# A change to a kernel

A Trainium2 kernel in raw Bass. Each change is traced through the code before it is run; then its result is given, and at the end why.

## The inputs

From the reference program:

~~~python
D_MODEL = 1024
BATCH = 1
SEQ = 256
DEPTH = 2
CHUNK = 64
Q_BLOCK = 128
EPS = 1e-6
POOL_WIDTH = D_MODEL // 4
POOL_WINDOWS = (2, 4, 8, 16)
POOL_GROUPS = len(POOL_WINDOWS)
POOL_GROUP_DIM = POOL_WIDTH // POOL_GROUPS
FOX_HEAD_DIM = 64
FOX_WIDTH = D_MODEL - POOL_WIDTH
FOX_HEADS = FOX_WIDTH // FOX_HEAD_DIM
SB_WIDTH = D_MODEL // 2
SB_HEAD_DIM = 64
SB_HEADS = SB_WIDTH // SB_HEAD_DIM
MLSTM_WIDTH = D_MODEL - SB_WIDTH
MLSTM_HEADS = 4
MLSTM_HEAD_DIM = MLSTM_WIDTH // MLSTM_HEADS
CONV_WIDTH = 4
D_FF = 7 * D_MODEL // 2
N_EXPERTS = 8
TOP_K = 2
EXPERT_ROWS = 128
EVEN_IN = POOL_WIDTH + 3 * FOX_WIDTH + FOX_HEADS
ODD_IN = 3 * SB_WIDTH + 4 * MLSTM_WIDTH + 2 * MLSTM_HEADS
kernel_name = 'hybrid_pool_fox_stickbreak_mlstm_moe_trunk'
F32 = jnp.float32
_drawn_inputs = setup_inputs
def setup_inputs(seed: int = 0) -> dict:
    key = jax.random.key(seed)
    ks = jax.random.split(key, 24)
    n_even = (DEPTH + 1) // 2
    n_odd = DEPTH // 2
    def dense(k, shape, fan_in):
        return jax.random.normal(k, shape, F32) * fan_in ** -0.5
    def gain(k, shape):
        return 1.0 + 0.1 * jax.random.normal(k, shape, F32)
    return {
        'x': jax.random.normal(ks[0], (BATCH, SEQ, D_MODEL), F32),
        'norm_mix_g': gain(ks[1], (DEPTH, D_MODEL)),
        'norm_ffn_g': gain(ks[2], (DEPTH, D_MODEL)),
        'norm_final_g': gain(ks[3], (D_MODEL,)),
        'ev_w_in': dense(ks[4], (n_even, D_MODEL, EVEN_IN), D_MODEL),
        'ev_b_forget': jax.random.uniform(ks[5], (n_even, FOX_HEADS), F32, 1.0, 6.0),
        'ev_pool_w': dense(ks[6], (n_even, POOL_GROUPS, POOL_GROUP_DIM, POOL_GROUP_DIM), POOL_GROUP_DIM),
        'ev_pool_scale': gain(ks[7], (n_even, POOL_WIDTH)),
        'ev_w_out': dense(ks[8], (n_even, D_MODEL, D_MODEL), D_MODEL),
        'ffn_w_gate': dense(ks[9], (n_even, D_MODEL, D_FF), D_MODEL),
        'ffn_w_up': dense(ks[10], (n_even, D_MODEL, D_FF), D_MODEL),
        'ffn_w_down': dense(ks[11], (n_even, D_FF, D_MODEL), D_FF),
        'od_w_in': dense(ks[12], (n_odd, D_MODEL, ODD_IN), D_MODEL),
        'od_b_igate': 0.1 * jax.random.normal(ks[13], (n_odd, MLSTM_HEADS), F32),
        'od_b_fgate': jax.random.uniform(ks[14], (n_odd, MLSTM_HEADS), F32, 3.0, 6.0),
        'od_conv_w': dense(ks[15], (n_odd, CONV_WIDTH, 2 * MLSTM_WIDTH), CONV_WIDTH),
        'od_head_norm_g': gain(ks[16], (n_odd, MLSTM_HEADS, MLSTM_HEAD_DIM)),
        'od_w_out': dense(ks[17], (n_odd, D_MODEL, D_MODEL), D_MODEL),
        'moe_w_router': dense(ks[18], (n_odd, D_MODEL, N_EXPERTS), D_MODEL),
        'moe_w_gate': dense(ks[19], (n_odd, N_EXPERTS, D_MODEL, D_FF), D_MODEL),
        'moe_w_up': dense(ks[20], (n_odd, N_EXPERTS, D_MODEL, D_FF), D_MODEL),
        'moe_w_down': dense(ks[21], (n_odd, N_EXPERTS, D_FF, D_MODEL), D_FF),
    }
def setup_inputs(seed=0):
    import zlib
    import numpy as np
    out = dict(_drawn_inputs(seed))
    spreads = {}
    factors = {'od_b_igate': 200.0}
    for name, (base, spread) in spreads.items():
        noise = np.random.default_rng([zlib.crc32(name.encode()), seed]).standard_normal(out[name].shape)
        drawn = base * np.exp(spread * noise) if base else spread * noise
        out[name] = __import__('jax').numpy.asarray(drawn.astype(out[name].dtype))
    for name, factor in factors.items():
        out[name] = (out[name] * factor).astype(out[name].dtype)
    return out
~~~

## The kernel

This version passes the check below. Parts that the changes do not touch are left out, as marked.

~~~python
from contextlib import ExitStack
import numpy as np
import concourse.bass as bass
from concourse import mybir
F32 = mybir.dt.float32
F32R = mybir.dt.float32r
I32 = mybir.dt.int32
ALU = mybir.AluOpType
ACT = mybir.ActivationFunctionType
AX = mybir.AxisListType.X
P = 128
SEQ = 256
T = SEQ // P
DM = 1024
DK = DM // P
# ... lines 16 to 18 left out
HD = 64
# ... lines 20 to 36 left out
SPLITS = 3
# ... lines 38 to 40 left out
WO_PIECES = 4
FFN_PIECES = 6 * NCH
N_WO0 = EVEN_PIECES
N_FFN = N_WO0 + WO_PIECES
# ... lines 45 to 94 left out
    ti, to = np.meshgrid(np.arange(SEQ), np.arange(SEQ), indexing="ij")
# ... lines 96 to 106 left out
    def fill(self, name, bank, signals=1):
        self.count[bank] += 1
        self.signals[bank] += signals
        self.uses[name] = (bank, self.count[bank], self.signals[bank])
# ... lines 111 to 144 left out
FFN_ORDER = []
for _c in range(NCH + 1):
    if _c < NCH:
        FFN_ORDER += [("g", _c, 0), ("u", _c, 0), ("g", _c, 1), ("u", _c, 1)]
    if _c:
        FFN_ORDER += [("d", _c - 1, 0), ("d", _c - 1, 1)]
def ends_a_fill(key):
# ... lines 152 to 158 stand in the diff
EXPERT_PIECES = len(EXPERT_ORDER)
assert EXPERT_PIECES == 2 * FULLS
def piece_size(key):
    kind, part, _ = key
    return PIECE if kind == "d" else PARTS[part][1]
def ends_a_product(key):
    kind, part, k = key
    if kind == "d":
# ... lines 167 to 183 left out
    before = (turn - 1) % TURNS
# ... lines 185 to 187 left out
DN = DM // NQ
# ... lines 189 to 193 left out
def plan_banks():
    banks = Banks()
# ... lines 196 to 216 left out
            if n == POOL_AT:
                banks.fill(("pool", g2), 4 + g2)
            if n == POOL_AT + 1:
                banks.fill(("poolmix", g2), 4 + g2)
    for t in range(T):
        for nh in range(2):
            banks.fill(("wout", 0, 2 * t + nh), 6 - 2 * t + nh)
# ... lines 224 to 230 stand in the diff
    banks.fill("mgate_rows", 5)
    banks.fill("mgate", 4)
    for n in range(len(ODD_JOBS)):
        banks.fill(("odd", n), 6 + n % 2)
        if n == ODD_SUMS_AFTER:
            banks.fill("mcum", 2)
        if n in ODD_ROWS_AFTER:
# ... lines 238 to 269 left out
    before = list(banks.count), list(banks.signals)
# ... lines 271 to 282 left out
def build_trunk(nc, x_d, w, cst_d, out_d):
    uses, bank_fills_per_item, bank_signals_per_item = plan_banks()
    with ExitStack() as ctx:
        def sb(name, shape, dt=F32):
            return ctx.enter_context(nc.sbuf_tensor(name, shape, dt))
        def sem(name):
            return ctx.enter_context(nc.semaphore(name))
# ... lines 290 to 299 left out
        def ps(use):
            return bank[uses[use][0]][:, :]
        def filled(use, item=0):
            b, _, n = uses[use]
            return s_filled[b], n + item * bank_signals_per_item[b]
        def drained(use, item=0):
            b, n, _ = uses[use]
            return s_drained[b], n + item * bank_fills_per_item[b]
        def fill_sem(use):
            return s_filled[uses[use][0]]
        def drain_sem(use):
            return s_drained[uses[use][0]]
        def open_bank(pe, use, item=0):
            b, n, _ = uses[use]
            if n > 1:
                pe.wait_ge(s_drained[b], n - 1 + item * bank_fills_per_item[b])
        raw = sb("raw", [P, RAW, PIECE])
        ring_at = nc.sbuf_base - RAW * PIECE * 4
        high = sb("high", [P, SPLITS, PIECE], F32R)
        low = sb("low", [P, SPLITS, PIECE], F32R)
        mix_h = sb("mix_h", [P, DK, SEQ], F32R)
        mix_h_at = nc.sbuf_base - DK * SEQ * 4
        mix_l = sb("mix_l", [P, DK, SEQ], F32R)
        assert nc.sbuf_base == ring_at + RING * 4
        ring = nc.alloc_sbuf_tensor_at("ring", [P, RING], F32, offset=ring_at)
        x = sb("x", [P, T, DM])
        hn = sb("hn", [P, T, DM])
        ht_h = sb("ht_h", [P, DK, SEQ], F32R)
        ht_at = nc.sbuf_base - DK * SEQ * 4
        ht_l = sb("ht_l", [P, DK, SEQ], F32R)
        cst = sb("cst", [P, C_BAND])
        g_row = sb("g_row", [P, DM])
        vec_rows = sb("vec_rows", [V_ALL, P])
        vec = sb("vec", [P, V_ALL])
        few_rows = sb("few_rows", [16, SEQ])
        w_small = sb("w_small", [P, DK, S_ALL])
        ws_h = sb("ws_h", [P, DK, S_ALL], F32R)
        ws_l = sb("ws_l", [P, DK, S_ALL], F32R)
        b_fgate = sb("b_fgate", [P, FOX_H])
        b_mgate = sb("b_mgate", [P, 2 * ML_H])
        ssq = sb("ssq", [P, 5, T, 2])
        inv_ms = sb("inv_ms", [P, 5, T])
        rstd = sb("rstd", [P, 5, T])
        unread = sb("unread", [P, T])
        route_i = sb("route_i", [1, 16], I32)
        s_cols = sb("s_cols", [P, S_COLS])
        arena = sb("arena", [P, ARENA])
        arena_at = nc.sbuf_base - ARENA * 4
        f_act_h = nc.alloc_sbuf_tensor_at("f_act_h", [P, 8, SEQ], F32R, offset=arena_at)
# ... lines 349 to 354 stand in the diff
        mq_in = nc.alloc_sbuf_tensor_at("mq_in", [P, 4, SEQ], F32, offset=mix_h_at + 4 * SEQ * 4)
        taken = [0, 0]
        def view(region, at, *shape):
            size = int(np.prod(shape))
            v = region[:, at:at + size]
            if len(shape) == 2:
                return v.rearrange("p (a b) -> p a b", a=shape[0])
            if len(shape) == 3:
# ... lines 363 to 375 left out
        frow = nc.alloc_sbuf_tensor_at("frow", [P, 384], F32R, offset=frow_at)
        fsel = nc.alloc_sbuf_tensor_at("fsel", [P, FOX_H], F32R, offset=frow_at + 4 * 384)
        fmask = nc.alloc_sbuf_tensor_at("fmask", [P, 384], F32R, offset=frow_at + 4 * (384 + 16))
        ident_r = nc.alloc_sbuf_tensor_at("ident_r", [P, P], F32R, offset=frow_at + 4 * (2 * 384 + 16))
        assert frow_at + 4 * (2 * 384 + 16 + P) <= arena_at + 4 * ARENA
        _, f_silu, f_v = layout(arena, (16, SEQ), (2, SEQ), (2, SEQ))
# ... lines 382 to 391 left out
        sgt = nc.alloc_sbuf_tensor_at("sgt", [P, NG, SEQ], F32R, offset=arena_at + 4 * (
# ... lines 393 to 431 left out
        fact_ready = sem("fact_ready")
# ... lines 433 to 444 left out
        hn_ready = sem("hn_ready")
        dve_step = sem("dve_step")
        act_step = sem("act_step")
        fu_ready = sem("fu_ready")
        fln_ready = sem("fln_ready")
        flf_ready = sem("flf_ready")
        frow_high = sem("frow_high")
# ... lines 452 to 458 stand in the diff
        mv_ones = sem("mv_ones")
        conv_ready = sem("conv_ready")
        conv_silu = sem("conv_silu")
        mr_ready = sem("mr_ready")
        mem_ready = sem("mem_ready")
        sbl_ready = sem("sbl_ready")
        sbsp_ready = sem("sbsp_ready")
# ... lines 466 to 486 left out
        def piece(buf, n, rows):
            return buf[:, raw_slot(n) if buf is raw else n % SPLITS, :].rearrange("p (k f) -> p k f", k=rows)
# ... lines 489 to 510 left out
        def product(key):
            kind, part, _ = key
# ... lines 513 to 525 left out
        def make_high(act, n):
            act.wait_ge(*raw_landed(n))
            if n == 0:
                for i in range(2):
                    nc.scalar.activation(first_halves(high)[i], first_halves(raw)[i], ACT.Copy).then_inc(high_ready, 1)
                return
            if n >= SPLITS:
                act.wait_ge(*used(n - SPLITS))
            nc.scalar.activation(high[:, n % SPLITS, :], raw[:, raw_slot(n), :], ACT.Copy).then_inc(high_ready, 1)
# ... lines 535 to 538 left out
        def first_high(act, i):
            act.wait_ge(*raw_landed(0))
            nc.scalar.activation(first_halves(high)[i], first_halves(raw)[i], ACT.Copy).then_inc(high_ready, 1)
# ... lines 542 to 556 left out
        def job_target(job):
# ... lines 558 to 560 left out
            cols = slice(idx * SEQ, (idx + 1) * SEQ)
# ... lines 562 to 577 left out
        def _(sp):
# ... lines 579 to 594 left out
            def expert_piece(wt, j):
                kind, part, k = EXPERT_ORDER[j]
# ... lines 597 to 658 left out
            for t in range(T):
                for half in range(2):
                    cols = slice(half * 512, half * 512 + 512)
# ... lines 662 to 665 left out
        def _(pe):
# ... lines 667 to 680 left out
            def mm3(out, l_high, l_low, r_high, r_low, start, stop):
                mm(out, l_high, r_high, start=start, stop=False)
                mm(out, l_high, r_low, start=False, stop=False)
                return mm(out, l_low, r_high, start=False, stop=stop)
            def project(stage, n, jobs, base):
# ... lines 686 to 689 left out
                wh, wl = piece(high, base + n, DK), piece(low, base + n, DK)
# ... lines 691 to 703 left out
                last.then_inc(fill_sem(use), 1)
            def small_projection(use, col, width, j):
# ... lines 706 to 713 left out
                last.then_inc(fill_sem(rows), 1)
            def small_columns(use, width):
# ... lines 716 to 720 left out
                last.then_inc(fill_sem(use), 1)
            def prefix_sums(use, src, width):
# ... lines 723 to 725 left out
                mm(ps(use)[:, width:2 * width], u_inc, src[:, 1, :], start=False,
                   stop=True).then_inc(fill_sem(use), 1)
            def output_piece(layer, base, j, tiles=(0, 1)):
                output_quarters(layer, base, j, range(2 * tiles[0], 2 * tiles[-1] + 2))
            def output_quarters(layer, base, j, quarters):
                pe.wait_ge(*split_done(base + j))
                wh, wl = piece(high, base + j, 2), piece(low, base + j, 2)
                for n in quarters:
                    t, cols = n // 2, slice(n % 2 * 512, n % 2 * 512 + 512)
# ... lines 735 to 741 left out
                    if j == WO_PIECES - 1:
                        last.then_inc(fill_sem(use), 1)
# ... lines 744 to 747 left out
            def pool_windows(g2):
                use = ("pool", g2)
                open_bank(pe, use)
                for g in range(2):
                    grp = 2 * g2 + g
                    o = ps(use)[g * HD:(g + 1) * HD, :]
                    cols = slice(grp * HD, (grp + 1) * HD)
# ... lines 755 to 757 left out
                last.then_inc(fill_sem(use), 1)
            def pool_mix(g2):
                use = ("poolmix", g2)
                open_bank(pe, use)
                mm(ps(use)[:, 0:SEQ], pool_w[:, g2, :], pooled[:, g2, :], start=True, stop=True).then_inc(
                    fill_sem(use), 1)
            def pair_values(use, h, v, weights):
                open_bank(pe, use)
                outs = [ps(use)[i * HD:(i + 1) * HD, 0:SEQ] for i in range(2)]
                cols = [slice((h + i) * HD, (h + i + 1) * HD) for i in range(2)]
                for i in range(2):
                    mm(outs[i], v[:, 0, cols[i]], weights[i][:, 0:SEQ], start=True, stop=False)
                for i in range(2):
                    mm(outs[i][:, P:SEQ], v[:, 1, cols[i]], weights[i][:, SEQ:384], start=False, stop=True).then_inc(
                        fill_sem(use), 1)
            def head_rows(h):
                return slice((h % 2) * HD, (h % 2 + 1) * HD)
            def forget_rows():
                open_bank(pe, "frows")
                mm(ps("frows")[:, 0:SEQ], fnlf[:, 0, :], u_inc_ones, start=True, stop=False)
                mm(ps("frows")[:, P:SEQ], fnlf[:, 1, :], u_inc, start=False, stop=True).then_inc(fill_sem("frows"), 1)
            def fox_scores(h):
# ... lines 780 to 797 left out
                for a in pair:
                    rows = head_rows(a)
                    mm(ps(("fox_s", a))[:, P:384], fq[rows, a // 2, P:SEQ], fk[rows, a // 2, :], start=False,
                       stop=True).then_inc(fill_sem(("fox_s", a)), 1)
            def fox_turn(h):
# ... lines 803 to 807 left out
                last.then_inc(fill_sem(use), 1)
# ... lines 809 to 816 left out
            for n in range(EVEN_STEPS):
# ... lines 818 to 822 left out
                if n == 1:
                    pe.wait_ge(vec_loaded, 16 * 4)
                    open_bank(pe, "vectors")
                    nc.tensor.transpose(ps("vectors")[:, 0:V_ALL], vec_rows[:, :], ident[0:V_ALL, 0:V_ALL]).then_inc(
                        fill_sem("vectors"), 1)
# ... lines 828 to 846 left out
                    pe.wait_ge(*drained(("even", POOL_JOB)))
                    for g2 in range(2):
                        pool_windows(g2)
                if n == POOL_AT + 1:
                    for g2 in range(2):
                        pe.wait_ge(*drained(("pool", g2)))
                        pool_mix(g2)
            for t in range(T):
# ... lines 855 to 874 stand in the diff
                pe.wait_ge(fact_ready, 4 * c + 2 * h + 2)
                for q in quarters:
                    t, cols = q // 2, slice(q % 2 * 512, q % 2 * 512 + 512)
                    if c == 0 and h == 0:
                        open_bank(pe, ("fdown", q))
                    for k in range(2):
                        a = (c % 2) * 4 + 2 * h + k
                        last = mm3(ps(("fdown", q)), f_act_h[:, a, t * P:(t + 1) * P], f_act_l[:, a, t * P:(t + 1) * P],
                                   wh[:, k, cols], wl[:, k, cols], c == 0 and h == 0 and k == 0,
                                   c == NCH - 1 and h == 1 and k == 1)
                    if c == NCH - 1 and h == 1:
                        last.then_inc(fill_sem(("fdown", q)), 1)
                return last
            for j, key in enumerate(FFN_ORDER[:-2]):
                kind, c, h = key
                pe.wait_ge(*split_done(N_FFN + j))
                last = ffn_down(N_FFN + j, c, h) if kind == "d" else ffn_gate_up(N_FFN + j, kind, c, h)
                if key in FFN_COUNTED:
                    last.then_inc(ffn_piece_used, 1)
            for t in range(T):
                for j in range(FFN_PIECES - 2, FFN_PIECES):
                    pe.wait_ge(*split_done(N_FFN + j))
                    last = ffn_down(N_FFN + j, *FFN_ORDER[j][1:], range(2 * t, 2 * t + 2))
# ... lines 898 to 901 left out
            def gate_rows(h):
                use = ("mrow", h)
                open_bank(pe, use)
# ... lines 905 to 910 left out
                last.then_inc(fill_sem(use), 1)
            def rows_to_columns():
                open_bank(pe, "mr")
# ... lines 914 to 918 left out
                last.then_inc(fill_sem("mr"), 1)
            def stick_scores(g):
# ... lines 921 to 928 left out
                for a in pair:
                    rows = head_rows(a)
                    mm(ps(("sb_z", a))[:, SEQ:384], sk[rows, a // 2, P:SEQ], sq[rows, a // 2, P:SEQ], start=True,
                       stop=True).then_inc(fill_sem(("sb_z", a)), 1)
            def stick_later(a):
# ... lines 934 to 939 left out
                mm(ps(use)[:, SEQ:384], l_str, sp_h[:, SEQ:384], start=True, stop=True).then_inc(fill_sem(use), 1)
# ... lines 941 to 945 left out
            def ml_scores(h):
# ... lines 947 to 951 left out
                mm(ps(use)[:, SEQ:384], mqk[:, 4 + h, P:SEQ], mqk[:, h, P:SEQ], start=True, stop=True).then_inc(
                    fill_sem(use), 1)
            def ml_values(h):
# ... lines 955 to 964 left out
                mm(o[:, 1, :], wt[:, SEQ:384], mv[:, ML_H + h, :], start=False, stop=True).then_inc(fill_sem(use), 1)
# ... lines 966 to 994 left out
            for h in range(ML_H):
# ... lines 996 to 1000 left out
                last.then_inc(fill_sem(use), 1)
# ... lines 1002 to 1008 left out
            def turned_rows(t):
                for half in range(2):
# ... lines 1011 to 1016 left out
                    last.then_inc(fill_sem(use), 1)
            def partial_logits(t):
                use = ("rparts", t)
                open_bank(pe, use)
                for half in range(2):
                    pe.wait_ge(*drained(("xt", t, half)))
                    for q in range(NQ):
# ... lines 1024 to 1026 left out
                        if half:
                            ins.then_inc(fill_sem(use), 1)
# ... lines 1029 to 1038 left out
            last.then_inc(fill_sem("router"), 1)
# ... lines 1040 to 1050 left out
            def expert_gate_up(j, item):
                key = EXPERT_ORDER[j]
                kind, part, k = key
# ... lines 1054 to 1097 left out
            def gather(half, k):
# ... lines 1099 to 1111 left out
                last.then_inc(fill_sem(use), 1)
            def combine(item):
# ... lines 1114 to 1117 left out
                for t in range(T):
                    for r in range(NG):
                        for part in (y_h, y_l):
                            first, final = r == 0 and part is y_h, r == NG - 1 and part is y_l
                            for q in range(NQ):
# ... lines 1123 to 1128 left out
                                if t == T - 1 and final:
                                    last.then_inc(fill_sem(use), 1)
            def expert_item(item, first=False):
                for j, key in enumerate(EXPERT_ORDER):
                    kind, part, k = key
# ... lines 1134 to 1186 left out
        def _(act):
# ... lines 1188 to 1192 left out
            def mix_high_part(chunk, use, scale=1.0):
                act.wait_ge(*filled(use))
                fn(mix_h[:, chunk, :], ps(use)[:, 0:SEQ], ACT.Copy, scale=scale).then_inc(mix_high, 1)
            def squares(j, added=None):
                if added is not None:
                    fn(unread[:, :], inv_ms[:, j - 1, :], ACT.Sqrt)
                for t in range(T):
                    if j == 0:
                        fn(hn[:, t, :], x[:, t, :], ACT.Square, accum_out=ssq[:, j, t, 0:1]).then_inc(ssq_ready, 1)
                    else:
                        for half in range(2):
# ... lines 1204 to 1207 left out
                            cols = slice(half * 512, half * 512 + 512)
# ... lines 1209 to 1212 left out
            def norm_banks(j, first=0, last=4):
                for i in range(first, last):
                    act.wait_ge(*filled(("norm", j, i)))
                    fn(ht_h[:, 2 * i:2 * i + 2, :], ps(("norm", j, i)).rearrange("p (k c) -> p k c", k=2),
                       ACT.Copy).then_inc(ht_high, 1)
# ... lines 1218 to 1230 left out
            fn(ws_h[:, :, :], w_small[:, :, :], ACT.Copy).then_inc(ws_high, 1)
            def fox_exp(h):
# ... lines 1233 to 1235 left out
                fn(fp[:, h % 4, P:384], ps(use)[:, P:384], ACT.Exp, bias=fmax[:, h, 1:2],
                   accum_out=fsum[:, h, 1:2]).then_inc(drain_sem(use), 1)
            def fox_turned(h):
                use = ("fox_pt", h)
                act.wait_ge(*filled(use))
                fn(fpt[:, h % 4, :], ps(use)[:, 0:384], ACT.Copy).then_inc(drain_sem(use), 1)
            for n in range(EVEN_STEPS):
# ... lines 1243 to 1249 left out
                if n % 2 and n < len(EVEN_JOBS):
                    act.wait_ge(*filled(("even", n)))
                    dst, scale, shape = job_target(EVEN_JOBS[n])
                    fn(dst, shape(ps(("even", n))), ACT.Copy, scale=scale).then_inc(drain_sem(("even", n)), 1)
                if n == EVEN_STEPS - 2:
                    fox_turned(FOX_TURNS[n] + 1)
                high_parts(n + SPLITS)
                if n == EVEN_SUMS_AFTER:
                    act.wait_ge(*filled("frows"))
                    fn(frow[:, 0:P], ps("frows")[:, 0:P], ACT.Copy)
                    fn(frow[:, P:384], ps("frows")[:, 0:SEQ], ACT.Copy).then_inc(frow_high, 1)
                    act.wait_ge(cst_loaded, 16)
                    fn(ident_r[:, :], ident, ACT.Copy)
                    fn(fmask[:, 0:P], cst[:, C_CM + P:C_CM + 2 * P], ACT.Copy)
                    fn(fmask[:, P:384], cst[:, C_CM:C_CM + 2 * P], ACT.Copy).then_inc(fmask_ready, 1)
                if n in FOX_TURNS and n < EVEN_STEPS - 2:
                    fox_turned(FOX_TURNS[n] + 1)
                if n in FOX_SCORES:
                    for i in range(2):
                        fox_exp(FOX_SCORES[n] + i)
# ... lines 1270 to 1291 stand in the diff
                        act_high_pair(c, h)
            high_parts(N_ODD)
            squares(2, ("fdown",))
            norm_banks(2)
            high_parts(N_ODD + 1, 2)
            log_of_1_plus_exp(me, mu_ready, 1, mln_ready)
            def stick_logs(g):
                for a in (g, g + 1):
# ... lines 1300 to 1319 left out
            for n in range(len(ODD_JOBS)):
                if n not in DVE_ODD_JOBS:
                    act.wait_ge(*filled(("odd", n)))
                    dst, scale, shape = job_target(ODD_JOBS[n])
                    func = ACT.Sigmoid if ODD_JOBS[n][1] == "mo" else ACT.Copy
                    fn(dst, shape(ps(("odd", n))), func, scale=scale).then_inc(drain_sem(("odd", n)), 1)
# ... lines 1326 to 1329 left out
                high_parts(N_ODD + n + SPLITS)
                if n in SB_LATER:
                    stick_weights(SB_LATER[n])
                if n == SILU_AT:
                    act.wait_ge(conv_ready, 8)
                    for half in range(2):
                        v = mqk[:, 4 * half:4 * half + 4, :]
                        fn(v, v, ACT.Silu).then_inc(conv_silu, 1)
# ... lines 1338 to 1353 left out
            def squares_of_router(t, half):
                act.wait_ge(*drained(("wout", 1, 2 * t + half)))
                cols = slice(half * 512, half * 512 + 512)
                fn(hn[:, t, cols], x[:, t, cols], ACT.Square, accum_out=ssq[:, 3, t, half:half + 1]).then_inc(
                    ssq_ready, 1)
            def scaled_high(t, cols):
                fn(hn_h[:, t, cols], x[:, t, cols], ACT.Copy, scale=rstd[:, 3, t:t + 1]).then_inc(hn_high, 1)
# ... lines 1361 to 1371 left out
            fn(xt[:, 0, 0:4, :].rearrange("p k c -> p (k c)"), ps(("xt", 0, 0)), ACT.Copy).then_inc(
                drain_sem(("xt", 0, 0)), 1)
            squares_of_router(1, 1)
            for t in range(T):
                act.wait_ge(*filled(("rparts", t)))
                fn(xt_parts[:, t, :], ps(("rparts", t))[:, 0:P], ACT.Copy).then_inc(drain_sem(("rparts", t)), 1)
# ... lines 1378 to 1383 left out
            def gathered_rows(half, k):
                use = ("gather", half, k)
                act.wait_ge(*filled(use))
                fn(xg_all[:, half * FIRST_ITEMS:(half + 1) * FIRST_ITEMS, k, :],
                   ps(use)[:, 0:GATHERED].rearrange("p (i s) -> p i s", i=FIRST_ITEMS), ACT.Copy,
                   scale=vec[:, V_GAIN + k:V_GAIN + k + 1]).then_inc(drain_sem(use), 1)
            def gate_silu(part, item):
                for r in range(NG):
# ... lines 1392 to 1395 left out
                    fn(m_silu[:, r, 0:WIDTHS[part]], ps(use)[:, 0:WIDTHS[part]], ACT.Silu).then_inc(drain_sem(use), 1)
            def expert_item(item, first=False):
# ... lines 1398 to 1401 left out
                for half in range(2):
# ... lines 1403 to 1405 left out
                    fn(sgt[:, 2 * half:2 * half + rows, :],
                       ps(use)[:, 0:rows * SEQ].rearrange("p (r c) -> p r c", r=rows), ACT.Copy).then_inc(
                           drain_sem(use), 1)
                gate_silu(1, item)
                for r in DOWN_ORDER:
                    use = ("md", r)
                    act.wait_ge(*filled(use, item))
                    fn(y_h[:, r, :], ps(use)[:, 0:DN], ACT.Copy).then_inc(y_high, 1)
# ... lines 1414 to 1426 left out
        def _(pool):
# ... lines 1428 to 1450 left out
            def mask_diagonals(v, mask, s):
                blocks = v.rearrange("p (b c) -> p b c", b=3)[:, 0:3:2, :]
                nc.gpsimd.tensor_tensor(blocks, blocks, mask[:, None, :].to_broadcast([P, 2, P]),
                                        ALU.mult).then_inc(s, 1)
# ... lines 1455 to 1470 left out
        def _(dve):
# ... lines 1472 to 1483 left out
            def norm_rows(j, t):
                norm_factor(j, t)
                dve.wait_ge(g_loaded, 16 * (j + 1))
                for half in range(2):
                    cols = slice(half * 512, half * 512 + 512)
                    V.scalar_tensor_tensor(hn[:, t, cols], x[:, t, cols], rstd[:, j, t:t + 1], g_row[:, cols], ALU.mult,
                                           ALU.mult).then_inc(hn_ready, 1)
            def norm_banks(j, first=0, last=4):
                for i in range(first, last):
                    dve.wait_ge(ht_high, 4 * j + i + 1)
                    V.tensor_tensor(ht_l[:, 2 * i:2 * i + 2, :], ps(("norm", j, i)).rearrange("p (k c) -> p k c", k=2),
                                    ht_h[:, 2 * i:2 * i + 2, :].bitcast(F32), ALU.subtract).then_inc(
                                        drain_sem(("norm", j, i)), 1)
            def copy_rows(use, width):
                rows = use + "_rows"
                dve.wait_ge(*filled(rows))
                V.tensor_copy(few_rows[0:width, :], ps(rows)[0:width, 0:SEQ]).then_inc(drain_sem(rows), 1)
            def low_parts(first, count=1):
                for n in range(first, first + count):
                    make_low(dve, n)
            def mix_low_part(chunk, use, number, scale=1.0):
                if number:
                    dve.wait_ge(mix_high, number)
                V.scalar_tensor_tensor(mix_l[:, chunk, :], ps(use)[:, 0:SEQ], scale, mix_h[:, chunk, :].bitcast(F32),
                                       ALU.mult, ALU.subtract).then_inc(drain_sem(use), 1)
            def drain_job(stage, jobs, n):
                dve.wait_ge(*filled((stage, n)))
                dst, scale, shape = job_target(jobs[n])
                V.tensor_scalar(dst, shape(ps((stage, n))), scale, None, ALU.mult).then_inc(
                    drain_sem((stage, n)), 1)
            def add_and_norm(j, added):
                for t in range(T):
                    for nh in range(2):
# ... lines 1517 to 1519 left out
                        V.tensor_tensor(quarter, quarter, ps(use), ALU.add).then_inc(drain_sem(use), 1)
# ... lines 1521 to 1524 left out
            def scale_router():
                dve.wait_ge(gate_w_loaded, 48)
                steps.done(V.memset(w_router, 0.0))
                V.tensor_tensor(w_router[:, :, 0:NE], w_small[:, :, S_R:S_R + NE],
                                vec[:, V_GAIN:V_GAIN + DK, None].to_broadcast([P, DK, NE]), ALU.mult).then_inc(
# ... lines 1530 to 1542 left out
            def forget_gates():
                dve.wait_ge(bias_loaded, 48)
                dve.wait_ge(*filled("fgate"))
                V.tensor_tensor(fu, ps("fgate")[:, 0:T * FOX_H].rearrange("p (t h) -> p t h", t=T),
                                row_bias(b_fgate, FOX_H), ALU.add).then_inc(drain_sem("fgate"), 1)
                dve.wait_ge(*drained("fgate"))
                V.scalar_tensor_tensor(fe, fu, -1.0, fu, ALU.mult, ALU.min).then_inc(fu_ready, 1)
# ... lines 1550 to 1554 left out
                V.tensor_scalar(fnlf.rearrange("p t (q i) -> p t q i", q=NQ)[:, :, :, 0:FOX_H],
                                flf[:, :, None, :].to_broadcast([P, T, NQ, FOX_H]), -1.0, None, ALU.mult).then_inc(
# ... lines 1557 to 1562 left out
            def fox_scaled(h):
# ... lines 1564 to 1567 left out
                V.tensor_scalar(buf[:, P:384], buf[:, P:384], finv[:, h, 1:2], None, ALU.mult).then_inc(fprob_ready, 1)
            for n in range(EVEN_STEPS):
# ... lines 1570 to 1577 left out
                if n == 1:
                    dve.wait_ge(*filled("vectors"))
                    V.tensor_copy(vec[:, :], ps("vectors")[:, 0:V_ALL]).then_inc(drain_sem("vectors"), 1)
# ... lines 1581 to 1587 left out
                for g2 in range(2):
                    if n == POOL_AT:
                        dve.wait_ge(*filled(("pool", g2)))
                        V.tensor_copy(pooled[:, g2, :], ps(("pool", g2))[:, 0:SEQ]).then_inc(
                            drain_sem(("pool", g2)), 1)
                low_parts(n + SPLITS)
                if n == EVEN_SUMS_AFTER:
                    dve.wait_ge(frow_high, 1)
                    for p0 in (GRP, 3 * GRP):
                        rows = slice(p0, p0 + GRP)
                        for cols, src in ((slice(0, P), slice(0, P)), (slice(P, 384), slice(0, SEQ))):
                            last = V.tensor_tensor(frow[rows, cols], ps("frows")[rows, src],
                                                   frow[rows, cols].bitcast(F32), ALU.subtract)
                    last.then_inc(drain_sem("frows"), 1)
                for g2 in range(2):
                    if n == POOL_AT + 1:
                        dve.wait_ge(*filled(("poolmix", g2)))
                        scale = vec[:, V_POOL + g2:V_POOL + g2 + 1]
                        steps.done(V.tensor_scalar(mix_h[:, g2, :], ps(("poolmix", g2))[:, 0:SEQ], scale, None,
                                                   ALU.mult))
# ... lines 1608 to 1621 stand in the diff
                    dve.wait_ge(fact_high, 4 * c + j + 1)
# ... lines 1623 to 1632 stand in the diff
            low_parts(N_ODD)
            add_and_norm(2, ("fdown",))
            copy_rows("mgate", 2 * ML_H)
            low_parts(N_ODD + 1, 2)
            dve.wait_ge(*filled("mgate"))
            V.tensor_tensor(mu, ps("mgate")[:, 0:T * 2 * ML_H].rearrange("p (t h) -> p t h", t=T),
                            row_bias(b_mgate, 2 * ML_H), ALU.add).then_inc(drain_sem("mgate"), 1)
            dve.wait_ge(*drained("mgate"))
            V.scalar_tensor_tensor(me, mu[:, :, ML_H:], -1.0, mu[:, :, ML_H:], ALU.mult, ALU.min).then_inc(mu_ready, 1)
            dve.wait_ge(mln_ready, 1)
            V.scalar_tensor_tensor(ml_lf, mu[:, :, ML_H:], 0.0, me, ALU.min, ALU.subtract).then_inc(mlf_ready, 1)
            def gate_columns():
                dve.wait_ge(*filled("mcum"))
                V.tensor_copy(m_rn_f, ps("mcum")[:, 0:T * ML_H].rearrange("p (t h) -> p t h", t=T)).then_inc(
                    drain_sem("mcum"), 1)
                dve.wait_ge(*drained("mcum"))
                steps.done(V.tensor_tensor(m_an, mu[:, :, 0:ML_H], m_rn_f, ALU.subtract))
            def gate_rows(h):
# ... lines 1651 to 1653 left out
                V.tensor_tensor(ml_f[:, 1, :], ps(use)[:, SEQ:2 * SEQ], ml_f[:, 0, :], ALU.subtract).then_inc(
                    drain_sem(use), 1)
# ... lines 1656 to 1658 left out
                V.scalar_tensor_tensor(ml_r[:, h, :], ml_r[:, h, :], -1.0, ml_f[:, 0, :], ALU.mult,
                                       ALU.min).then_inc(mr_ready, 1)
                dve.wait_ge(mr_ready, h + 1)
            def conv_chunk(k):
# ... lines 1663 to 1666 left out
                n = steps.mark(V.tensor_scalar(dst, src, tap(TAPS - 1), None, ALU.mult))
                for d in range(1, TAPS):
                    steps.wait(n)
                    ins = V.scalar_tensor_tensor(dst[:, d:], src[:, 0:SEQ - d], tap(TAPS - 1 - d), dst[:, d:],
                                                 ALU.mult, ALU.add)
# ... lines 1672 to 1675 left out
            def stick_parts(g):
                for a in (g, g + 1):
# ... lines 1678 to 1680 left out
                    V.scalar_tensor_tensor(sb_sp[:, a % 3, :], z, 0.0, sb_l[:, a % 2, :], ALU.max,
                                           ALU.add).then_inc(sbsp_ready, 1)
                    V.scalar_tensor_tensor(sb_w[:, a % 4, :], z, 0.0, sb_l[:, a % 2, :], ALU.min,
                                           ALU.subtract).then_inc(drain_sem(use), 1)
            def stick_later(g):
                for a in (g, g + 1):
# ... lines 1687 to 1690 left out
                    V.tensor_tensor(buf, buf, ps(use)[:, 0:384], ALU.subtract).then_inc(drain_sem(use), 1)
# ... lines 1692 to 1695 left out
            def ml_weighted(h):
# ... lines 1697 to 1699 left out
                V.scalar_tensor_tensor(ml_w[:, h % 4, :], ml_e[h], P ** -0.5, ps(use)[:, 0:384], ALU.mult,
                                       ALU.mult).then_inc(drain_sem(use), 1)
            def ml_divided(g):
# ... lines 1703 to 1713 left out
                last.then_inc(drain_sem(use), 1)
            for n in range(len(ODD_JOBS)):
# ... lines 1716 to 1733 left out
                if n == ROWS_TURNED_AT:
                    dve.wait_ge(*filled("mr"))
                    V.tensor_tensor(m_em, ps("mr")[:, 0:T * ML_H].rearrange("p (t h) -> p t h", t=T), m_rn_f,
                                    ALU.subtract).then_inc(drain_sem("mr"), 1)
# ... lines 1738 to 1755 left out
            for t in range(T):
# ... lines 1757 to 1759 left out
                V.tensor_tensor(ml_h[:, t, :], ml_h[:, t, :], ml_o[:, t, :], ALU.mult).then_inc(md_ready, 1)
# ... lines 1761 to 1783 left out
            def add_output(t, nh):
# ... lines 1785 to 1787 left out
                V.tensor_tensor(quarter, quarter, ps(use), ALU.add).then_inc(drain_sem(use), 1)
            def turned_part(t, half):
                use = ("xt", t, half)
                dve.wait_ge(*filled(use))
                V.tensor_copy(xt[:, t, 4 * half:4 * half + 4, :].rearrange("p k c -> p (k c)"), ps(use)).then_inc(
                    drain_sem(use), 1)
            def scaled_low(t, cols, n):
                dve.wait_ge(hn_high, n)
                V.scalar_tensor_tensor(hn_l[:, t, cols], x[:, t, cols], rstd[:, 3, t:t + 1],
                                       hn_h[:, t, cols].bitcast(F32), ALU.mult, ALU.subtract).then_inc(hn_split, 1)
# ... lines 1798 to 1885 left out
            for t in range(T):
                for half in range(2):
                    cols = slice(half * 512, half * 512 + 512)
# ... lines 1889 to 1911 left out
            def gated_rows(item, q, t):
                cols = x[:, t, q * DN:(q + 1) * DN]
# ... lines 1914 to 1954 left out
            def final_rows(t):
                norm_factor(4, t)
                for half in range(2):
                    cols = slice(half * 512, half * 512 + 512)
# ... lines 1959 to 1984 left out
~~~

## The check

Each version is built for the chip and then run in the instruction-level simulator with its race detector on. The run must end, and the outputs must be finite and agree with the reference within bounds. A version can fail by a data race, a semaphore race, a deadlock, NaN or inf, wrong values, a read of memory that it has not written, or a refusal by the build. The simulator fills memory that was never written with NaN and refuses most reads of bytes that still belong to an earlier tile. The race detector takes semaphore waits and drains, with what follows from them, as order. Queue order serves between TensorE's matmuls and transposes, except in the row-tile case below; on another engine it does not order a compute instruction's write after an earlier compute instruction's read, whatever the distance. It also counts as data races, when nothing orders them, two engines on one PSUM bank and 32-partition quadrant, reads included; two matmuls from different row tiles of one tiling mode into one bank and quadrant; and two Pool instructions in which different Q7 cores both read or both write the same 16 partitions, the cores being counted from each operand's start partition. A wait on an engine's compute instruction covers its earlier compute instructions. Most reads of SBUF or PSUM bytes last written under another tensor's name are refused, padding included.

## Change 1, to the kernel above

~~~diff
--- before.py
+++ after.py
@@ -152,7 +152,7 @@
     kind, c, h = key
     if kind == "d":
         return ("fdown", 3) if (c, h) == (NCH - 1, 1) else None
-    return ("gu", c, 2 * h + 1) if kind == "u" else None
+    return kind, c, 2 * h + 1
 FFN_COUNTED = [k for k in FFN_ORDER if ends_a_fill(k) is None]
 EXPERT_ORDER = [(kind, part, k) for part in range(len(PARTS)) for kind in "gu" for k in range(DK)]
 EXPERT_ORDER += [("d", part, m) for part in range(len(PARTS)) for m in range(DPAIRS[part])]
@@ -224,7 +224,8 @@
     norm(1)
     for c in range(NCH):
         for j in range(4):
-            banks.fill(("gu", c, j), j)
+            banks.fill(("g", c, j), j % 2)
+            banks.fill(("u", c, j), 2 + j % 2)
     for n in range(4):
         banks.fill(("fdown", n), 4 + n)
     norm(2)
@@ -349,6 +350,8 @@
         f_act_l = nc.alloc_sbuf_tensor_at("f_act_l", [P, 8, SEQ], F32R, offset=arena_at + 8 * SEQ * 4)
         sel_all = nc.alloc_sbuf_tensor_at("sel_all", [P, T, NE * SLOTS], F32R,
                                           offset=arena_at + (NE + 1) * DK * SLOTS * 4)
+        ht_both = nc.alloc_sbuf_tensor_at("ht_both", [P, 2 * DK * SEQ], F32R, offset=ht_at)
+        ht_pairs = ht_both[:, :].rearrange("p (s k c) -> p s k c", s=2, k=DK)
         expert_rows = nc.alloc_sbuf_tensor_at("expert_rows", [P, 2 * DK * SEQ], F32, offset=ht_at)
         hn_h = ht_h[:, :, :].rearrange("p (t k) c -> p t (k c)", t=T)
         hn_l = ht_l[:, :, :].rearrange("p (t k) c -> p t (k c)", t=T)
@@ -452,7 +455,9 @@
         fmax_ready = sem("fmax_ready")
         fmask_ready = sem("fmask_ready")
         fprob_ready = sem("fprob_ready")
+        fhalf_ready = sem("fhalf_ready")
         fsilu_ready = sem("fsilu_ready")
+        fgated_ready = sem("fgated_ready")
         mu_ready = sem("mu_ready")
         mln_ready = sem("mln_ready")
         mlf_ready = sem("mlf_ready")
@@ -855,20 +860,21 @@
                 output_half(WO_PIECES - 1, t)
             transposes_of_norm(1)
             def ffn_gate_up(n, kind, c, h):
-                g = 0 if kind == "g" else 1
                 wh, wl = piece(high, n, DK), piece(low, n, DK)
                 for j in (2 * h, 2 * h + 1):
-                    use = ("gu", c, j)
-                    if g == 0:
-                        open_bank(pe, use)
+                    use = (kind, c, j)
+                    open_bank(pe, use)
                     cols = slice((j % 2) * P, (j % 2 + 1) * P)
+                    both = ps(use).rearrange("p (s c) -> p s c", s=2)
                     for k in range(DK):
-                        if (g, c, j) == (0, 0, 0) and k % 2 == 0:
+                        if (kind, c, j) == ("g", 0, 0) and k % 2 == 0:
                             pe.wait_ge(*drained(("norm", 1, k // 2)))
-                        last = mm3(ps(use)[:, g * SEQ:(g + 1) * SEQ], wh[:, k, cols], wl[:, k, cols], ht_h[:, k, :],
-                                   ht_l[:, k, :], k == 0, k == DK - 1)
-                    if g:
-                        last.then_inc(fill_sem(use), 1)
+                        if k < DK - 1:
+                            mm(both, wh[:, k, cols], ht_pairs[:, :, k, :], start=k == 0, stop=False)
+                        mm(both[:, 0, :], wl[:, k, cols], ht_h[:, k, :], start=False, stop=False)
+                        if k == DK - 1:
+                            last = mm(both, wh[:, k, cols], ht_pairs[:, :, k, :], start=False, stop=True)
+                    last.then_inc(fill_sem(use), 1)
                 return last
             def ffn_down(n, c, h, quarters=range(4)):
                 wh, wl = piece(high, n, 2), piece(low, n, 2)
@@ -1270,22 +1276,29 @@
             squares(1, ("wout", 0))
             norm_banks(1)
             high_parts(N_FFN + 2)
+            def second_halves(kind, c, h):
+                for j in (2 * h, 2 * h + 1):
+                    use = (kind, c, j)
+                    act.wait_ge(*filled(use))
+                    if (c, h) != (0, 0):
+                        act.wait_ge(fgated_ready if kind == "g" else fact_ready, 4 * c + j - 1)
+                    fn((f_silu if kind == "g" else f_v)[:, j % 2, :], ps(use)[:, SEQ:2 * SEQ],
+                       ACT.Copy).then_inc(fhalf_ready, 1)
             def silu_pair(c, h):
                 for j in (2 * h, 2 * h + 1):
-                    act.wait_ge(*filled(("gu", c, j)))
-                    if (c, h) != (0, 0):
-                        b = (c, j - 2) if h else (c - 1, j + 2)
-                        act.wait_ge(*drained(("gu",) + b))
-                    fn(f_silu[:, j % 2, :], ps(("gu", c, j))[:, 0:SEQ], ACT.Silu).then_inc(fsilu_ready, 1)
+                    act.wait_ge(*drained(("g", c, j)))
+                    fn(f_silu[:, j % 2, :], f_silu[:, j % 2, :], ACT.Silu).then_inc(fsilu_ready, 1)
             def act_high_pair(c, h):
                 for j in (2 * h, 2 * h + 1):
-                    act.wait_ge(*drained(("gu", c, j)))
+                    act.wait_ge(fgated_ready, 4 * c + j + 1)
                     fn(f_act_h[:, (c % 2) * 4 + j, :], f_v[:, j % 2, :], ACT.Copy).then_inc(fact_high, 1)
             for j, (kind, c, h) in enumerate(FFN_ORDER):
                 if j >= SPLITS:
+                    kind, c, h = FFN_ORDER[j - SPLITS]
+                    if kind != "d":
+                        second_halves(kind, c, h)
                     high_parts(N_FFN + j)
-                    kind, c, h = FFN_ORDER[j - SPLITS]
-                    if kind == "u":
+                    if kind == "g":
                         silu_pair(c, h)
                     kind, c, h = FFN_ORDER[j - SPLITS - 1] if j > SPLITS else ("", 0, 0)
                     if kind == "u":
@@ -1608,14 +1621,23 @@
                         mix_low_part(g2, ("poolmix", g2), 0, scale)
             add_and_norm(1, ("wout", 0))
             low_parts(N_FFN + 2)
+            def gate_sums(c, h):
+                for j in (2 * h, 2 * h + 1):
+                    use = ("g", c, j)
+                    dve.wait_ge(fhalf_ready, 8 * c + 4 * h + j % 2 + 1)
+                    V.tensor_tensor(f_silu[:, j % 2, :], f_silu[:, j % 2, :], ps(use)[:, 0:SEQ],
+                                    ALU.add).then_inc(drain_sem(use), 1)
             def gated_pair(c, h):
                 for j in (2 * h, 2 * h + 1):
-                    use = ("gu", c, j)
+                    use = ("u", c, j)
+                    dve.wait_ge(fhalf_ready, 8 * c + 4 * h + 2 + j % 2 + 1)
+                    V.tensor_tensor(f_v[:, j % 2, :], f_v[:, j % 2, :], ps(use)[:, 0:SEQ],
+                                    ALU.add).then_inc(drain_sem(use), 1)
+                for j in (2 * h, 2 * h + 1):
                     dve.wait_ge(fsilu_ready, 4 * c + j + 1)
-                    if (c, h) != (0, 0):
-                        dve.wait_ge(fact_ready, 4 * c + j - 1)
-                    V.tensor_tensor(f_v[:, j % 2, :], f_silu[:, j % 2, :], ps(use)[:, SEQ:2 * SEQ],
-                                    ALU.mult).then_inc(drain_sem(use), 1)
+                    dve.wait_ge(*drained(("u", c, j)))
+                    V.tensor_tensor(f_v[:, j % 2, :], f_v[:, j % 2, :], f_silu[:, j % 2, :],
+                                    ALU.mult).then_inc(fgated_ready, 1)
             def act_low_pair(c, h):
                 for j in (2 * h, 2 * h + 1):
                     a = (c % 2) * 4 + j
@@ -1623,10 +1645,12 @@
                     V.tensor_tensor(f_act_l[:, a, :], f_v[:, j % 2, :], f_act_h[:, a, :].bitcast(F32),
                                     ALU.subtract).then_inc(fact_ready, 1)
             for j in range(SPLITS, FFN_PIECES):
-                low_parts(N_FFN + j)
                 kind, c, h = FFN_ORDER[j - SPLITS]
+                if kind == "g":
+                    gate_sums(c, h)
                 if kind == "u":
                     gated_pair(c, h)
+                low_parts(N_FFN + j)
                 kind, c, h = FFN_ORDER[j - SPLITS - 1] if j > SPLITS else ("", 0, 0)
                 if kind == "u":
                     act_low_pair(c, h)
~~~

### Trace

1. Hunks in order.
- `ends_a_fill`: "g" and "u" pieces both return `(kind, c, 2*h+1)`, so only "d" pieces stay in `FFN_COUNTED`.
- `plan_banks`: `("g",c,j)` goes to bank `j%2`, `("u",c,j)` to bank `2+j%2`.
- New `ht_both` [P, 4096] F32R at `ht_at`; view `ht_pairs` p s k c.
- New semaphores `fhalf_ready`, `fgated_ready`.
- `ffn_gate_up`: a whole bank per use; `wh` times `ht_pairs[:, :, k, :]` into `both`, `wl` times `ht_h` into `both[:, 0, :]`; a fill on every use.
- ACT: new `second_halves` copies PSUM columns 256:512 into `f_silu` or `f_v`; Silu in place; `act_high_pair` waits on `fgated_ready`; loop reordered.
- DVE: new `gate_sums`; `gated_pair` adds, then multiplies; `low_parts` moved behind them.

2. Does `ht_both` cover the right bytes? `ht_at = nc.sbuf_base - DK * SEQ * 4` is taken right after `ht_h`, so it is the start of `ht_h`, which is 8·256·4 = 8192 bytes per partition. `ht_l` is allocated next with the same size. `ht_both` spans 16384 bytes: s=0 is `ht_h`, s=1 is `ht_l`. The geometry fits, and the s step of 2048 elements stays inside the row of 4096.

3. Who writes these bytes, and under which name, before the first read through `ht_both`? The first read is `mm(both, wh[:, k, cols], ht_pairs[:, :, k, :], start=k == 0, stop=False)` at ("g",0,0), k=0, behind `pe.wait_ge(*drained(("norm", 1, 0)))`. The last writers are both `norm_banks(1)`: ACT `fn(ht_h[:, 2 * i:2 * i + 2, :], ...)` and DVE `V.tensor_tensor(ht_l[:, 2 * i:2 * i + 2, :], ...)`. The diff leaves `ht_h = sb("ht_h", ...)` and `ht_l = sb("ht_l", ...)` as tensors of their own, and does not turn them into views of `ht_both`. `ht_both` is a separate tensor from `nc.alloc_sbuf_tensor_at("ht_both", ...)`, and the diff, the only place where the name occurs, holds no write to it. So every byte read through `ht_pairs` was last written as `ht_h` or `ht_l`.

4. Do the existing aliases show that such a read is accepted? `hn_h` and `hn_l` are rearrangements of `ht_h[:, :, :]` and `ht_l[:, :, :]`, so they keep the name. `f_act_h` is written as `f_act_h` in `act_high_pair` and read as `f_act_h` in `ffn_down`; `frow` is written and read as `frow`. The uses of `ring`, `expert_rows` and `mq_in` are left out. No printed alias reads across names. The check refuses a matmul's read of bytes last written under another tensor's name, so the matmul of step 3 is refused on every schedule. Its order is sound: the drain of ("norm",1,0) is raised by the DVE subtraction, which waited on `ht_high`.

5. Are the new operands legal for the build? `both` is 2×256 = 512 fp32, exactly one 2 KiB bank, the limit for one matmul output according to the Trainium skill, "PSUM — Partial Sum Buffer". The moving operand is [128, 2, 256], 512 elements, F32R like `wh`. ACT `Copy` reads PSUM and writes SBUF F32. The DVE adds take one PSUM input each; the multiply takes two SBUF inputs from partition 0. `ht_both` takes no new space. The body of `mm` and the semaphore total are left out; two more semaphores is small growth.

6. Accumulation. At k=0 `start=True` clears the bits of the bank and writes all 512 columns. The `wl` matmul adds to columns 0:256. At k=7 the `wl` matmul comes first and the wide one last, with the fill. Columns 0:256 hold wh·h + wl·h and columns 256:512 hold wh·l. Their sum equals the three terms of `mm3`.

7. `fhalf_ready` counts. ACT meets the pieces in the order g(c,0), u(c,0), g(c,1), u(c,1), two increments each; "d" pieces add none. For c=0: g j=0,1 give 1,2; u give 3,4; g j=2,3 give 5,6; u give 7,8. `gate_sums` waits for `8c+4h+j%2+1`: 1,2 then 5,6. `gated_pair` waits for 3,4 then 7,8. For c=3, h=1, u, j=3 the wait is 24+4+2+1+1 = 32, the 32nd copy. The counts agree, and the same waits keep the ACT and DVE reads of one bank apart.

8. Bank reuse. `open_bank` waits for the previous drain, raised by the DVE add, which followed ACT's copy. ("g",0,2) on bank 0 opens after the drain of ("g",0,0). The first uses of banks 0 to 3 wait for whichever use `plan_banks` counted before them.

9. Can `f_silu` be overwritten early? The copy for ("g",c,j) waits for `fgated_ready >= 4c+j-1`. For (0,2) that is 1, the multiply of j=0, which read slot 0. That multiply waited on `fsilu_ready` 1, so the Silu of j=0 on ACT is covered too. For (1,0) it is 3, the multiply of j=2. The Silu waits on the drain of the add, and the multiply waits on the Silu. The slot is ordered.

10. Can `f_v` be overwritten early? The copy for ("u",0,2) waits for `fact_ready >= 1`, raised by `act_low_pair` for j=0, which waited on `fact_high` 1. Both readers of slot 0 are covered. On DVE the multiply waits on `drained(("u",c,j))`, the add before it.

11. Deadlock? Index the pieces p: g00=0, u00=1, g01=2, u01=3, g10=4. At piece p ACT runs the halves of p, `high_parts(p+3)`, Silu if p is "g", and the high pair of p-1 if that is "u". At p=2 the halves need `fgated_ready` 1,2, from DVE at p=1, which needs ACT halves at p=1 and Silu at p=0, both earlier. `high_parts(5)` needs `used` of piece 2, whose fills ACT has just awaited. At p=3 the halves need `fact_ready` 1,2, from DVE's low pair at p=2, which needs ACT's high pair at p=2. PE's `split_done` for p+3 comes from DVE after its sums of p, which need only the fill of p. No cycle appears in the printed lines. The body of `used` and the tail after ACT's loop, which must handle the last pieces, are left out; the loop ends at piece `FFN_PIECES-4`, and the last "u" piece stands at `FFN_PIECES-5`, since four "d" pieces do not all trail it.

12. Correction of that count. The order ends with g,u,g,u of NCH-1, then d(NCH-2,0), d(NCH-2,1), d(NCH-1,0), d(NCH-1,1): four "d" pieces do trail. The last "u" is at `FFN_PIECES-5`, and its high and low pairs run at p = `FFN_PIECES-4`, the last trip. Nothing is missed.

13. Weighing. Counts, bank order, slot reuse and arithmetic close on printed lines, and no operand breaks a hardware rule. One fault is certain: the first wide matmul of ("g",0,0) reads through `ht_both` bytes last written as `ht_h` and `ht_l`. The code ahead of it is unchanged, so this read should be met first, and the simulator is expected to refuse it.

Verdict before the run: it reads memory that it has not written, or goes out of bounds (chance of passing: 6 in 100).

### Result

The version read memory that it had not written, or went out of bounds.

~~~text
RuntimeError: Attempt to read data for sbuf tensor ht_both_53 (id: 36) accessed memory that's potentially conflicting with
  - ht_h (line 288, 
~~~

## Trying a fix

Steps 3 and 4 found it. ht_both_53 (id: 36) is the added alias read by ffn_gate_up; ht_h is the tensor its bytes were written under. Line 288 is the failing version's `return` in `sb`; the message is cut there. ht_l needs the same cure: one owner for both.

~~~diff
--- before.py
+++ after.py
@@ -326,7 +326,9 @@
         x = sb("x", [P, T, DM])
         hn = sb("hn", [P, T, DM])
-        ht_h = sb("ht_h", [P, DK, SEQ], F32R)
-        ht_at = nc.sbuf_base - DK * SEQ * 4
-        ht_l = sb("ht_l", [P, DK, SEQ], F32R)
+        ht_both = sb("ht_both", [P, 2 * DK * SEQ], F32R)
+        ht_at = nc.sbuf_base - 2 * DK * SEQ * 4
+        ht_pairs = ht_both[:, :].rearrange("p (s k c) -> p s k c", s=2, k=DK)
+        ht_h = ht_pairs[:, 0, :, :]
+        ht_l = ht_pairs[:, 1, :, :]
         cst = sb("cst", [P, C_BAND])
         g_row = sb("g_row", [P, DM])
@@ -351,6 +353,4 @@
         sel_all = nc.alloc_sbuf_tensor_at("sel_all", [P, T, NE * SLOTS], F32R,
                                           offset=arena_at + (NE + 1) * DK * SLOTS * 4)
-        ht_both = nc.alloc_sbuf_tensor_at("ht_both", [P, 2 * DK * SEQ], F32R, offset=ht_at)
-        ht_pairs = ht_both[:, :].rearrange("p (s k c) -> p s k c", s=2, k=DK)
         expert_rows = nc.alloc_sbuf_tensor_at("expert_rows", [P, 2 * DK * SEQ], F32, offset=ht_at)
         hn_h = ht_h[:, :, :].rearrange("p (t k) c -> p t (k c)", t=T)
~~~

Writes through ht_h and ht_l and reads through ht_pairs now carry one tensor name. The space stays 16384 bytes per partition, and ht_at still marks its start, so expert_rows does not move. Risks are a left-out line that needs ht_h to be a tensor handle rather than a view, and a later fault hidden by the refused first matmul. The counts traced for the banks and half copies close, so a pass is likely. Chance of passing: 82 in 100.

The patched version passed the check.

The run confirms that one allocation with two views removes the refusal, and that behind the refused read lay no second fault that this check can find. It was one run of the whole patch, in the simulator and not on a chip. The patch only quiets the check: addresses, waits and data flow are the same as before. It gives up no overlap and no part of the change, and the printed lines show no other place to mend.

## Why change 1 failed

The deciding rule comes from the check, not from a skill page: most reads of bytes last written under another tensor's name, this matmul's among them, are refused, whatever the order. Before the change `mm3` read `ht_h[:, k, :]` and `ht_l[:, k, :]` under the names that wrote them.

By the code only the checker objects: the bytes are written and ordered by `drained(("norm", 1, k // 2))`, provided `ht_l` lies directly after `ht_h` (not run on a chip).

The trace in hindsight. Step 3 decided it, and it holds. Step 11 was false in "since four "d" pieces do not all trail it": four do trail, d(NCH-2,0), d(NCH-2,1), d(NCH-1,0), d(NCH-1,1), as step 12 corrected; the indices `FFN_PIECES-5` and `FFN_PIECES-4` recount correctly. Step 11 was also false in calling the tail after ACT's loop left out: its start is printed, with `high_parts(N_ODD)` and `squares(2, ("fdown",))`, and no printed line of it calls `second_halves`, `silu_pair` or `act_high_pair`. It need not handle the last pieces either, since the last trip of the loop does, as step 12 says. Its claim that DVE's sums of p need only the fill of p holds for TensorE's part alone: the sums wait on `fhalf_ready`, and the copies that raise it also wait on `fgated_ready` or `fact_ready`, from earlier pieces.

Step 2 took the adjacency of `ht_h` and `ht_l` from the allocation order; the patched version has it by construction. Steps 5, 8 and 11 rested on left-out lines: `mm`, the semaphore total, the earlier bank uses and `used`. The message comes from the simulator, so the build accepted the new operands. The patched version keeps every wait and count of steps 6 to 12, which settles those doubts for the simulator.

To carry over. When a change lays a new `alloc_sbuf_tensor_at` tensor over existing SBUF tensors to read them as one operand, list who last writes those bytes and under which name before the first read. The check refuses most reads of bytes last written under another tensor's name, while views of one tensor share its name.
